# A change to a kernel

A Trainium2 kernel in raw Bass. Each change is traced through the code before it is run; then its result is given, and at the end why.

## The inputs

From the reference program:

~~~python
D_MODEL = 2048
BATCH = 1
SEQ = 256
DEPTH = 1
CHUNK = 64
HG_HEADS = 8
HG_DK = 128
HG_DV = 128
HG_WIDTH = HG_HEADS * HG_DV
AT_HEADS = 16
AT_DH = 64
AT_WIDTH = AT_HEADS * AT_DH
LEFT_CHUNKS = 8
BAND = (LEFT_CHUNKS + 1) * CHUNK
REL_CLIP = 256
N_REL = 2 * REL_CLIP + 1
D_FF = 4 * D_MODEL
N_BRANCH = 2
EPS = 1e-6
D_IN = 4 * HG_WIDTH + 3 * AT_WIDTH + N_BRANCH * D_MODEL
SPLIT_POINTS = (HG_WIDTH, 2 * HG_WIDTH, 3 * HG_WIDTH, 4 * HG_WIDTH,
                4 * HG_WIDTH + AT_WIDTH, 4 * HG_WIDTH + 2 * AT_WIDTH, 4 * HG_WIDTH + 3 * AT_WIDTH)
N_META = 16
GRID_W = 64
Q_BLOCK = 128
HEAD_DIM = 128
MIX_WIDTH = D_MODEL
A_WIDTH = MIX_WIDTH // 2
A_HEADS = A_WIDTH // HEAD_DIM
A_KV_HEADS = 2
A_GROUP = A_HEADS // A_KV_HEADS
B_WIDTH = MIX_WIDTH - A_WIDTH
B_V_DIM = HEAD_DIM
B_QK_DIM = HEAD_DIM // 2
B_HEADS = B_WIDTH // B_V_DIM
ROPE_THETA = 10000.0
NORM_EPS = 1e-6
A_Q_COLS = A_HEADS * HEAD_DIM
A_KV_COLS = A_KV_HEADS * HEAD_DIM
A_GATE_COLS = A_WIDTH
def setup_inputs(seed=0):
    out = dict(first_inputs(seed))
    for name, value in second_inputs(seed + 1).items():
        if name != "x":
            out[name + "_2"] = value
    return out
def setup_inputs(seed=0):
    import zlib
    import numpy as np
    out = dict(_drawn_inputs(seed))
    spreads = {}
    factors = {'hg_norm_w': 6.973,
     'rel_bias': 6.157,
     'norm_mix_w': 4.584,
     'norm_mlp_w': 2.704,
     'q_norm_g_2': 8.0,
     'k_norm_g_2': 8.0,
     'lambda_q1_2': 3.106,
     'subln_g_2': 4.403,
     'post_norm_g_2': 3.845}
    for name, (base, spread) in spreads.items():
        noise = np.random.default_rng([zlib.crc32(name.encode()), seed]).standard_normal(out[name].shape)
        drawn = base * np.exp(spread * noise) if base else spread * noise
        out[name] = __import__('jax').numpy.asarray(drawn.astype(out[name].dtype))
    for name, factor in factors.items():
        out[name] = (out[name] * factor).astype(out[name].dtype)
    return out
~~~

## The kernel

This version passes the check below. Parts that the changes do not touch are left out, as marked.

~~~python
import math
from contextlib import ExitStack
import numpy as np
import concourse.bass as bass
from concourse import mybir
ACT = mybir.ActivationFunctionType
ALU = mybir.AluOpType
AX = mybir.AxisListType
F32 = mybir.dt.float32
F32R = mybir.dt.float32r
P = 128
D = 2048
T = 256
NT = T // P
META = 16
TM = T + META
KT = D // P
HG = 8
AH = 16
DH = 64
N_REL = 513
REL_CLIP = 256
H2 = 8
# ... lines 24 to 26 left out
CW = 512
CK = 2
NC = KT // CK
SLOTS = 4
LEAD = 4
C_IN = 0
G_IN = 22
C_BR = C_IN + G_IN * NC
C_OUT = C_BR + 4 * NC
C_FF = C_OUT + 4 * NC
QUARTERS = 4
C_IN2 = C_FF + QUARTERS * 8 * NC
# ... lines 39 to 42 left out
SETS_BEFORE_2 = (G_IN + 8 + 4 + 32) // 2
# ... lines 44 to 48 left out
B_UNITS = H2 * NT
UNITS = 2 * B_UNITS
# ... lines 51 to 57 stand in the diff
    if 0 <= pos < B_UNITS:
        return pos
# ... lines 60 to 62 left out
def program(nc, x, w_in, lb_logits, hg_norm_w, rel_bias, w_branch_a, w_branch_b, w_out, norm_mix_w,
# ... lines 64 to 66 left out
    with ExitStack() as ctx:
        def sb(name, shape, dt=F32):
            return ctx.enter_context(nc.sbuf_tensor(name, shape, dt))
        def sem(name):
            return ctx.enter_context(nc.semaphore(name))
        raw = sb("raw", [P, SLOTS, CK, CW])
        whi = sb("whi", [P, SLOTS, CK, CW], F32R)
        wlo = sb("wlo", [P, SLOTS, CK, CW], F32R)
        xhi = sb("xhi", [P, KT, TM], F32R)
        xlo = sb("xlo", [P, KT, TM], F32R)
        ident = sb("ident", [P, P])
        ones = sb("ones", [P, P])
# ... lines 79 to 84 stand in the diff
        gvec = sb("gvec", [P, 4])
        subg = sb("subg", [P, 1])
        lamv = sb("lamv", [P, 4, DH])
        lams = sb("lams", [P, 8])
        eps_t = sb("eps_t", [P, 1])
        ss = sb("ss", [P, 16])
        sq = sb("sq", [P, 3, NT, 4])
        rstd = sb("rstd", [P, 16])
# ... lines 93 to 99 left out
        ps = ctx.enter_context(nc.psum_tensor("ps", [P, 8, 512], F32))
        def at(name, kib, shape, dt=F32):
            with ExitStack() as tmp:
                if kib:
                    tmp.enter_context(nc.sbuf_tensor(name + "_pad", [P, int(kib * 256)], F32))
                return tmp.enter_context(nc.sbuf_tensor(name, shape, dt))
        x_nat = at("x_nat", 32, [P, NT, D])
        meta_nat = at("meta_nat", 80, [META, D])
        junk = at("junk", 72, [P, D])
# ... lines 109 to 114 stand in the diff
        aq = at("aq", 32, [P, HG, T])
        ak = at("ak", 40, [P, HG, T])
        av = at("av", 48, [P, NT, AH * DH])
# ... lines 118 to 135 left out
        prob_t = at("prob_t", 112.5, [P, 2, 3 * P])
        part_a = at("part_a", 88, [P, 4, T])
# ... lines 138 to 143 stand in the diff
        fin_w = at("fin_w", 80, [P, D])
        kb = at("kb", 0, [P, H2, TM])
        qb = at("qb", 8.5, [P, H2, T])
        v_nat = at("v_nat", 17, [P, 10, NT, P])
# ... lines 148 to 156 stand in the diff
        qg = at("qg", 96, [P, 4, TM])
        qsq = at("qsq", 100.25, [P, 4, TM])
        qrot = at("qrot", 104.5, [P, 4, TM])
        p2 = at("p2", 108.75, [P, 4, 2, TM])
        ob2 = at("ob2", 0, [P, H2, T])
# ... lines 162 to 171 left out
        pe_done = sem("pe_done")
        set_free = [sem(f"set_free{i}") for i in range(2)]
        kvb_free = sem("kvb_free")
        x_in = [sem("x_in0"), sem("x_in1")]
        ident_in, mixw_in, c_in, meta_in = [sem(n) for n in ("ident_in", "mixw_in", "c_in", "meta_in")]
        mask_in, h_in, finw_in, postw_in = [sem(n) for n in ("mask_in", "h_in", "finw_in", "postw_in")]
        rel_in = [sem("rel_in0"), sem("rel_in1")]
        rel_ready = sem("rel_ready")
        n_ss, n_sum, n_sd, n_rs, n_un0, n_un1, n_tr, n_hi = [sem(n) for n in (
# ... lines 181 to 186 stand in the diff
        m_ss, m_sd, m_un, m_tr, m_hi, meta_ready, m_w = [sem(n) for n in ("m_ss", "m_sd", "m_un", "m_tr", "m_hi", "meta_ready", "m_w")]
        e_sig = sem("e_sig")
        dve_step = sem("dve_step")
        sp_turn = sem("sp_turn")
        hg_s, hg_m, hg_acc, hg_q, hg_k, hg_g = [sem(n) for n in ("hg_s", "hg_m", "hg_acc", "hg_q", "hg_k", "hg_g")]
        hg_o, hg_os, hg_o2, hg_ss, hg_sd, hg_rs, hg_t, hg_y, hg_hi, ya_ready = [sem(n) for n in (
# ... lines 193 to 198 left out
        nr_ev, nr_ss, nr_sd, nr_rs, nr_rot, nr_sin, nr_cos, nr_done = [sem(n) for n in (
            "nr_ev", "nr_ss", "nr_sd", "nr_rs", "nr_rot", "nr_sin", "nr_cos", "nr_done")]
# ... lines 201 to 211 left out
        def pset(s):
            return ps[:, 2 * s:2 * s + 2, :].rearrange("p b (x c) -> p (b x) c", x=2)
        misc = ps[:, 4:8, :]
        def spread(a, *dims):
            return bass.AP(a.tensor, a.offset, [list(a.ap[0])] + [list(d) for d in dims])
        def row_all(w, n):
            return bass.AP(w.tensor, w.offset, [[0, P], [1, n]])
        def set_needs():
            n = [SETS_BEFORE_2 + 3] * 2
            need = {}
            for j in range(5, G_IN2):
                s = (j - 5) % 2
                need[j] = n[s]
                n[s] += 1
                if j == 5:
# ... lines 227 to 232 stand in the diff
            def chunk(c0, k, src):
                if not isinstance(c0, int) or c0 + k >= SLOTS:
                    sp.wait_ge(wlo_ready, c0 + k - SLOTS + 1)
                    sp.sem_inc(sp_turn, 1)
                sp.dma_start(raw[:, k % SLOTS], src).then_inc(raw_in[k % SLOTS], 16)
            def rows(w, k, cols):
                return w[:, CK * k:CK * k + CK, cols]
# ... lines 240 to 276 left out
        def _(pe):
            mm = nc.tensor.matmul
            def chunk_t(c0, k, kt0, xh, xl, outs, n, first, last, shared=True):
                pe.wait_ge(wlo_ready, c0 + k + 1)
                for j in range(CK):
                    kt = kt0 + j
                    for b in range(4):
                        cols = slice(b * P, (b + 1) * P)
                        for i, (w, v) in enumerate(((whi, xh), (whi, xl), (wlo, xh))):
                            start = first and j == 0 and i == 0 and (b % 2 == 0 or not shared)
                            ins = mm(outs[b], w[:, k % SLOTS, j, cols], v[:, kt, 0:n], start=start,
                                     stop=last and j == CK - 1 and i == 2, skip_group_check=True)
                ins.then_inc(pe_done, 1)
            def chunk_n(c0, k, kt0, xh, xl, s, first, last):
                pe.wait_ge(wlo_ready, c0 + k + 1)
                for j in range(CK):
                    kt = kt0 + j
                    for t in range(NT):
                        toks = slice(t * P, (t + 1) * P)
                        for i, (v, w) in enumerate(((xh, whi), (xh, wlo), (xl, whi))):
                            ins = mm(ps[:, 2 * s + t, :], v[:, kt, toks], w[:, k % SLOTS, j, :],
                                     start=first and j == 0 and i == 0,
                                     stop=last and j == CK - 1 and i == 2, skip_group_check=True)
# ... lines 300 to 312 stand in the diff
                                                  normed[:, t, kt * P:(kt + 1) * P], ident[:])
                    if kt % 2 == 1:
                        ins.then_inc(n_tr, 1)
            def turn_meta():
                pe.wait_ge(m_un, 1)
                for kt in range(KT):
                    ins = nc.tensor.transpose(ps[:, 3, kt * META:(kt + 1) * META],
# ... lines 320 to 326 stand in the diff
                    pe.wait_ge(hg_q, level)
                if level > 1:
                    pe.wait_ge(hg_k, level - 1)
                if level < LEVELS - 1:
                    for i in range(HG * NT):
                        hd, toks = i // NT, slice((i % NT) * P, (i % NT + 1) * P)
                        ins = mm(misc[:, i // 4, (i % 4) * P:(i % 4 + 1) * P], kr[:, hd, toks],
                                 qp[:, hd, toks], start=True, stop=True)
                else:
                    for hd in range(HG):
                        ins = mm(misc[:, hd // 4, (hd % 4) * P:(hd % 4 + 1) * P], kr[:, hd, 0:P],
# ... lines 338 to 415 left out
            with pe.Fori(0, 4) as n:
                c0 = C_BR + NC * n
                for s, (yh, yl) in enumerate(((ya_hi, ya_lo), (yb_hi, yb_lo))):
                    pe.wait_ge(set_free[s], G_IN // 2 + n)
                    if s == 1:
# ... lines 421 to 451 stand in the diff
                else:
                    pe.wait_ge(vt_c[b % 2], (b - 4) // 2 + 1)
                o = ps[:, 4 + b % 4, :]
                nc.tensor.transpose(o[:, 0:P], v_t[:, b, 0:P], ident[:])
                nc.tensor.transpose(o[:, P:T], v_t[:, b, P:T], ident[:])
                nc.tensor.transpose(o[0:META, T:T + P], v_t[:, b, T:TM], ident[:]).then_inc(vt_t[b % 2], 1)
            def rope_squares(n, s):
                pe.wait_ge(nr_ev, 2 * n + 1)
                if n == 0:
                    pe.wait_ge(set_free[0], SETS_BEFORE_2 + 3)
                    pe.wait_ge(set_free[1], SETS_BEFORE_2 + 3)
                for i in range(2):
                    src = qsq[:, i, :] if n == 0 else qsq[:, 2 * i:2 * i + 2, 0:T]
                    w = TM if n == 0 else 2 * T
                    ins = mm(ps[:, 2 * s + i, 0:w], ones[:], src, start=True, stop=True)
# ... lines 467 to 472 stand in the diff
                    ins = mm(ps[:, 2 * s + i, 0:w], turn[:], src, start=True, stop=True)
                ins.then_inc(nr_rot, 1)
            def scores(u):
                hd, t = divmod(u % B_UNITS, NT)
# ... lines 477 to 532 left out
            pe.wait_ge(c_in, 16 * N_CONST)
            for j in range(G_IN2):
                c0 = C_IN2 + NC * j
                kv = j < 5
                if kv and j % 2 == 0:
                    for s in range(2):
# ... lines 539 to 544 stand in the diff
                else:
                    s = (j - 5) % 2
                    pe.wait_ge(set_free[s], need2[j])
# ... lines 548 to 553 stand in the diff
                        values_turn(2 * (k - 1))
                        values_turn(2 * (k - 1) + 1)
                    for n, jn in enumerate((5, 8, 9)):
                        if j == jn and k == 1:
                            rope_squares(n, (1, 0, 1)[n])
                        if j == jn and k == 4:
# ... lines 560 to 565 stand in the diff
                    for k in range(NC):
                        mixer = 1 if k < NC // 2 else 0
                        pe.wait_ge((ya2_ready, yb2_ready)[mixer], 1 + k % (NC // 2) // 2)
                        chunk_n(C_OUT2 + 2 * NC * i + NC * s, k, CK * (k % (NC // 2)), yt_hi[mixer], yt_lo[mixer],
                                s, k == 0, k == NC - 1)
        @block.scalar
        def _(act):
            f = nc.scalar.activation
            def split_hi(c0, k):
                act.wait_ge(raw_in[k % SLOTS], 4 * c0 + 16 * (k // SLOTS + 1))
                if not isinstance(c0, int) or c0 + k >= SLOTS:
                    act.wait_ge(pe_done, c0 + k - SLOTS + 1)
# ... lines 578 to 592 stand in the diff
                act.wait_ge(x_in[t], 16)
                for i in range(4):
                    cols = slice(i * CW, (i + 1) * CW)
# ... lines 596 to 602 stand in the diff
                act.wait_ge(meta_in, 16)
                act.wait_ge(n_hi, KT)
                f(junk[0:META, :], meta_nat[:], ACT.Square, accum_out=ss[0:META, 8:9]).then_inc(m_ss, 1)
                act.wait_ge(m_ss, 1)
                f(ss[0:META, 8:9], ss[0:META, 8:9], ACT.Sqrt, bias=eps_t[0:META], scale=1.0 / D).then_inc(m_sd, 1)
# ... lines 608 to 611 left out
            def sigmoid(dst, s, done):
                f(dst, pset(s), ACT.Sigmoid).then_inc(done, 1)
# ... lines 614 to 682 left out
            with act.Fori(0, 4) as n:
                for k in range(NC):
# ... lines 685 to 705 stand in the diff
                    dst = (ya_hi, yb_hi)[g // 2]
                    f(dst[:, 4 * (g % 2):4 * (g % 2) + 4, :], relu2[:], ACT.Copy).then_inc(up_hi, 1)
# ... lines 708 to 751 stand in the diff
                f(v_meta[:, b, :], ps[0:META, 4 + b % 4, T:T + P], ACT.Copy).then_inc(vt_c[1], 1)
            def rope_root(n, s):
                act.wait_ge(nr_ss, n + 1)
                if n == 0:
                    dst, src = qsq[:, 0:2, :], ps[:, 2 * s:2 * s + 2, 0:TM]
                else:
                    dst, src = qsq[:, :, 0:T], pset(s)
# ... lines 759 to 775 left out
            def side(pos):
# ... lines 777 to 780 left out
                if POS_BN < pos <= POS_BN + 4:
                    i = pos - POS_BN - 1
                    act.wait_ge(bn_ss, i + 1)
                    f(obr[:, 2 * i:2 * i + 2, :], ps[:, 4 + i, :].rearrange("p (x c) -> p x c", x=2), ACT.Sqrt,
                      bias=eps_t[:], scale=1.0 / P).then_inc(bn_sd, 1)
            def y_upper(mixer, i, src, ready, done):
                act.wait_ge(ready, i + 1)
                f(yt_hi[mixer][:, 4 * i:4 * i + 4, :], src[:, 4 * i:4 * i + 4, :], ACT.Copy).then_inc(done, 1)
# ... lines 789 to 794 stand in the diff
                        if j == jn and k == 2:
                            rope_root(n, (1, 0, 1)[n])
# ... lines 797 to 817 left out
        def _(dve):
            tt, ts, stt = nc.vector.tensor_tensor, nc.vector.tensor_scalar, nc.vector.scalar_tensor_tensor
            steps = [0]
            def own(ins):
                steps[0] += 1
                ins.then_inc(dve_step, 1)
                dve.wait_ge(dve_step, steps[0])
# ... lines 825 to 841 stand in the diff
            nc.vector.memset(eps_t[:], EPS).then_inc(setup, 1)
# ... lines 843 to 849 stand in the diff
                dve.wait_ge(c_in, 16 * N_CONST)
                own(tt(lbs[:, 0], lbt[:, 0], lbt[:, 1], ALU.max))
                own(tt(lbt[:, 0], lbt[:, 0], lbs[:, 0], ALU.subtract))
                tt(lbt[:, 1], lbt[:, 1], lbs[:, 0], ALU.subtract).then_inc(lb_max, 1)
# ... lines 854 to 859 stand in the diff
                own(nc.vector.reciprocal(rstd[0:META, 8:9], ss[0:META, 8:9]))
                ts(meta_nat[:], meta_nat[:], rstd[0:META, 8:9], None, ALU.mult).then_inc(m_un, 1)
                dve.wait_ge(lb_exp, 1)
                own(tt(lbs[:, 1], lbe[:, 0], lbe[:, 1], ALU.add))
# ... lines 864 to 981 left out
            with dve.Fori(0, 4) as n:
                c0 = C_BR + NC * n
# ... lines 984 to 986 left out
                tt(part_a[:], pset(0), gates[:, bass.ds(4 * n, 4), :], ALU.mult).then_inc(set_free[0], 1)
                for k in range(4, 8):
                    split_lo(c0, LEAD + k)
                dve.wait_ge(pe_done, c0 + 8)
                tt(part_b[:], pset(1), gates[:, bass.ds(4 * n + 16, 4), :], ALU.mult).then_inc(set_free[1], 1)
                dve.wait_ge(br_hi, n + 1)
# ... lines 993 to 1014 stand in the diff
                    tt(dl[:, bs, :], relu2[:], dh[:, bs, :], ALU.subtract).then_inc(up_ready, 1)
# ... lines 1016 to 1043 stand in the diff
                nc.vector.tensor_copy(v_meta[:, b, :], ps[0:META, 4 + b % 4, T:T + P]).then_inc(vt_c[0], 1)
            def rope_inverse(n, i):
                dve.wait_ge(nr_sd, n + 1)
                v = qsq[:, i:i + 1, :] if n == 0 else qsq[:, 2 * i:2 * i + 2, 0:T]
                nc.vector.reciprocal(v, v).then_inc(nr_rs, 1)
            def rope_sin(n, s):
                dve.wait_ge(nr_rot, n + 1)
                if n == 0:
                    tt(qrot[:, 0:2, :], ps[:, 2 * s:2 * s + 2, 0:TM], spread(sin_t[:], [0, 2], [1, TM]),
# ... lines 1053 to 1065 stand in the diff
                hd, t = divmod(u % B_UNITS, NT)
                dve.wait_ge(u_s, u + 1)
# ... lines 1068 to 1094 left out
            def side(pos):
# ... lines 1096 to 1101 left out
                if POS_BN + 1 < pos <= POS_BN + 5:
                    i = pos - POS_BN - 2
                    dve.wait_ge(bn_sd, i + 1)
                    nc.vector.reciprocal(obr[:, 2 * i:2 * i + 2, :], obr[:, 2 * i:2 * i + 2, :]).then_inc(bn_rs, 1)
            def y_lower(mixer, i, src, upper, ready):
                dve.wait_ge(upper, i + 1)
                tt(yt_lo[mixer][:, 4 * i:4 * i + 4, :], src[:, 4 * i:4 * i + 4, :],
                   yt_hi[mixer][:, 4 * i:4 * i + 4, :], ALU.subtract).then_inc(ready, 1)
# ... lines 1110 to 1118 stand in the diff
                    for n, jn in enumerate((5, 8, 9)):
                        if j == jn and k in (3, 4):
# ... lines 1121 to 1151 left out
        def _(pool):
# ... lines 1153 to 1156 left out
            small = [
# ... lines 1158 to 1160 left out
                (gvec[:, 1:2], q_norm_g_2[0].rearrange("(p k) -> p k", k=1)),
                (gvec[:, 2:3], k_norm_g_2[0].rearrange("(p k) -> p k", k=1)),
                (gvec[:, 3:4], subln_g_2[0].rearrange("(p k) -> p k", k=1)),
                (lamv[:, 0], row_all(lambda_q1_2, DH)), (lamv[:, 1], row_all(lambda_k1_2, DH)),
# ... lines 1165 to 1170 stand in the diff
            assert len(small) == N_CONST
            load(meta_nat[:], meta_tokens_2).then_inc(meta_in, 16)
            for dst, src in small:
                load(dst, src).then_inc(c_in, 16)
            load(masks[:], level_masks).then_inc(mask_in, 16)
            def level_add(level, i):
                pool.wait_ge(hg_m, 2 * level + i + 1)
                half = slice(8 * i, 8 * i + 8)
# ... lines 1179 to 1224 left out
            with pool.Fori(0, 4) as n:
                pool.wait_ge(set_free[1], G_IN // 2 + n + 1)
                tt(both[:], part_a[:], part_b[:], ALU.add).then_inc(br_m, 1)
            pool.wait_ge(br_ready, 4)
            load(fin_w[:], row_all(norm_final_w, D)).then_inc(finw_in, 16)
            with pool.Fori(0, QUARTERS) as q:
# ... lines 1231 to 1236 stand in the diff
                nb = 2 if n == 0 else 4
                dst = ka[:] if n == 0 else qa[:, 4 * (n - 1):4 * n, :]
                v, r, q = qg[:, 0:nb, 0:w], qrot[:, 0:nb, 0:w], qsq[:, 0:nb, 0:w]
                tt(v, v, spread(cos_t[:], [0, nb], [1, w]), ALU.mult).then_inc(nr_cos, 1)
# ... lines 1241 to 1281 left out
    col = np.concatenate([np.arange(T) % 64, np.zeros(META, int)]).astype(f32)
    ang = np.stack([row[:, None] * inv_freq, col[:, None] * inv_freq]).astype(f32)
    half = np.concatenate([ang[0], ang[0], ang[1], ang[1]], axis=1).T
# ... lines 1285 to 1309 left out
~~~

## The check

Each version is built for the chip and then run in the instruction-level simulator with its race detector on. The run must end, and the outputs must be finite and agree with the reference within bounds. A version can fail by a data race, a semaphore race, a deadlock, NaN or inf, wrong values, a read of memory that it has not written, or a refusal by the build. The simulator fills memory that was never written with NaN and refuses most reads of bytes that still belong to an earlier tile.

## Change 1, to the kernel above

~~~diff
--- before.py
+++ after.py
@@ -51,7 +51,7 @@
 POS_BN = 23
 POS_A = 28
 LAMBDA_INIT = 0.8 - 0.6 * math.exp(-0.3 * 0)
-N_CONST = 16
+N_CONST = 17
 E_STEP = {g: n for n, g in enumerate([0, 1, 2, 3, 6, 7])}
 N_E1 = len(E_STEP)
 def unit_at(pos):
@@ -79,6 +79,7 @@
         mix_w = sb("mix_w", [P, KT])
         mlp_w = sb("mlp_w", [P, KT])
         pre_w = sb("pre_w", [P, KT])
+        fin_k = sb("fin_k", [P, KT])
         lbt = sb("lbt", [P, 2, HG])
         lbe = sb("lbe", [P, 2, HG])
         lbs = sb("lbs", [P, 4, HG])
@@ -109,6 +110,7 @@
         junk_b = at("junk_b", 108, [P, D])
         junk3 = at("junk3", 56, [P, D])
         junk3_b = at("junk3_b", 64, [P, D])
+        junk_out = at("junk_out", 100, [P, D])
         meta_t = at("meta_t", 88, [P, KT, META])
         qp = at("qp", 16, [P, HG, T])
         v_hg = at("v_hg", 24, [P, NT, HG * P])
@@ -138,6 +140,8 @@
         part_b = at("part_b", 92, [P, 4, T])
         both = at("both", 96, [P, 4, T])
         h = at("h", 32, [P, NT, D])
+        x2hi = at("x2hi", 48, [P, KT, T], F32R)
+        x2lo = at("x2lo", 64, [P, KT, T], F32R)
         normed = at("normed", 56, [P, NT, D])
         relu = at("relu", 88, [P, 4, T])
         relu2 = at("relu2", 96, [P, 4, T])
@@ -148,9 +152,11 @@
         v_meta = at("v_meta", 27, [META, 10, P])
         ka = at("ka", 48, [P, KV2, TM])
         qa = at("qa", 51, [P, H2, T])
-        v_t = at("v_t", 60, [P, 10, TM])
-        oa = at("oa", 60, [P, H2, T])
-        ob = at("ob", 68, [P, H2, T])
+        row_s = at("row_s", 59, [P, TM])
+        diag = at("diag", 76.5, [P, NT, P])
+        v_t = at("v_t", 60.25, [P, 10, TM])
+        oa = at("oa", 60.0625, [P, H2, T])
+        ob = at("ob", 68.0625, [P, H2, T])
         pt2 = at("pt2", 76.5, [P, 2, 3 * P])
         ga = at("ga", 80, [P, H2, T])
         gb = at("gb", 88, [P, H2, T])
@@ -181,6 +187,7 @@
             "n_ss", "n_sum", "n_sd", "n_rs", "n_un0", "n_un1", "n_tr", "n_hi")]
         x_ready = sem("x_ready")
         f_w, f_sq, f_un = sem("f_w"), sem("f_sq"), sem("f_un")
+        r_diag, r_mm, r_ready, nr_raw, g_raw = [sem(n) for n in ("r_diag", "r_mm", "r_ready", "nr_raw", "g_raw")]
         h_ready = sem("h_ready")
         setup = sem("setup")
         lb_max, lb_exp, lam_sum, lam_exp = [sem(n) for n in ("lb_max", "lb_exp", "lam_sum", "lam_exp")]
@@ -227,6 +234,11 @@
                     n[1] += 1
             return need, n
         need2, sets_before_out2 = set_needs()
+        out_free = [G_IN // 2 + 4 + n // 2 + 1 for n in range(4)]
+        down_free = [G_IN // 2 + 8 + 4 * (QUARTERS - 1) + g // 2 + 1 for g in range(4)]
+        def turned(n, i):
+            o = (i % 2) * T
+            return ps[:, 4 + 2 * (n % 2) + i // 2, o:o + T]
         block = ctx.enter_context(nc.Block())
         @block.sync
         def _(sp):
@@ -300,13 +312,24 @@
                 ins.then_inc(pe_done, 1)
             def blocks(s):
                 return [pset(s)[:, b, :] for b in range(4)]
-            def turn_normed(b):
+            def turn_group(b, n, freed):
+                pe.wait_ge(set_free[n % 2], freed)
+                if n >= 2:
+                    pe.wait_ge(x_ready, KT * b + 4 * n - 4)
+                for i in range(4):
+                    kt = 4 * n + i
+                    for t in range(NT):
+                        ins = nc.tensor.transpose(turned(n, i)[:, t * P:(t + 1) * P],
+                                                  h[:, t, kt * P:(kt + 1) * P], ident[:])
+                    if i % 2 == 1:
+                        ins.then_inc(n_tr, 1)
+            def turn_normed():
                 for kt in range(KT):
                     if kt % 4 == 0:
-                        pe.wait_ge(n_un0, 4 * b + kt // 4 + 1)
-                        pe.wait_ge(n_un1, 4 * b + kt // 4 + 1)
+                        pe.wait_ge(n_un0, kt // 4 + 1)
+                        pe.wait_ge(n_un1, kt // 4 + 1)
                     if kt >= 8 and kt % 2 == 0:
-                        pe.wait_ge(x_ready, KT * b + kt - 6)
+                        pe.wait_ge(x_ready, kt - 6)
                     for t in range(NT):
                         o = (kt % 2) * T + t * P
                         ins = nc.tensor.transpose(ps[:, 4 + (kt % 8) // 2, o:o + P],
@@ -320,7 +343,7 @@
                                               meta_nat[:, kt * P:(kt + 1) * P], ident[0:META, 0:META])
                 ins.then_inc(m_tr, 1)
             pe.wait_ge(ident_in, 16)
-            turn_normed(0)
+            turn_normed()
             def level_scores(level):
                 pe.wait_ge(hg_m, 2 * level) if level else None
                 if level:
@@ -421,31 +444,36 @@
                         pe.wait_ge(at_y, AH // 2)
                     for k in range(NC // 2):
                         chunk_t(c0, NC // 2 * s + k, CK * k, yh, yl, blocks(s), T, k == 0, k == NC // 2 - 1)
-            with pe.Fori(0, 2) as i:
-                for s in range(2):
-                    pe.wait_ge(set_free[s], G_IN // 2 + 4 + i)
-                    for k in range(NC):
+            for n in range(4):
+                pe.wait_ge(set_free[n % 2], G_IN // 2 + 4 + n // 2)
+                for k in range(NC):
+                    if n == 0:
                         pe.wait_ge(br_ready, k // 2 + 1)
-                        chunk_n(C_OUT + 2 * NC * i + NC * s, k, CK * k, xhi, xlo, s, k == 0, k == NC - 1)
-            turn_normed(1)
-            def quarter(q):
+                    if n >= 1 and k == 2:
+                        turn_group(1, n - 1, out_free[n - 1])
+                    chunk_n(C_OUT + NC * n, k, CK * k, xhi, xlo, n % 2, k == 0, k == NC - 1)
+            def quarter(q, first=False, last=False):
                 c0 = C_FF + 8 * NC * q
                 for g in range(4):
                     pe.wait_ge(set_free[g % 2], G_IN // 2 + 6 + 4 * q + g // 2)
                     for k in range(NC):
-                        if g == 0:
+                        if first and g == 0:
+                            if k == 2:
+                                turn_group(1, 3, out_free[3])
                             pe.wait_ge(x_ready, KT + CK * (k + 1))
-                        chunk_t(c0 + NC * g, k, CK * k, xhi, xlo, blocks(g % 2), T, k == 0, k == NC - 1)
+                        chunk_t(c0 + NC * g, k, CK * k, x2hi, x2lo, blocks(g % 2), T, k == 0, k == NC - 1)
                 for g in range(4):
                     pe.wait_ge(set_free[g % 2], G_IN // 2 + 8 + 4 * q + g // 2)
                     for k in range(NC):
                         pe.wait_ge(up_ready, 4 * q + k // 2 + 1)
                         uh, ul = (ya_hi, ya_lo) if k < NC // 2 else (yb_hi, yb_lo)
+                        if last and g >= 1 and k == 2:
+                            turn_group(2, g - 1, down_free[g - 1])
                         chunk_n(c0 + 4 * NC + NC * g, k, CK * (k % (NC // 2)), uh, ul, g % 2, k == 0, k == NC - 1)
-            with pe.Fori(0, QUARTERS - 1) as q:
+            quarter(0, first=True)
+            with pe.Fori(1, QUARTERS - 1) as q:
                 quarter(q)
-            quarter(QUARTERS - 1)
-            turn_normed(2)
+            quarter(QUARTERS - 1, last=True)
             def values_turn(b):
                 if b < 4:
                     pe.wait_ge(kvb_free, 2)
@@ -467,6 +495,7 @@
                 ins.then_inc(nr_ss, 1)
             def rope_turn_halves(n, s):
                 pe.wait_ge(nr_sd, n + 1)
+                pe.wait_ge(nr_ev, 2 * n + 2)
                 for i in range(2):
                     src = qg[:, i, :] if n == 0 else qg[:, 2 * i:2 * i + 2, 0:T]
                     w = TM if n == 0 else 2 * T
@@ -539,6 +568,8 @@
                         pe.wait_ge(set_free[s], SETS_BEFORE_2 + j // 2)
                     outs = [ps[:, b, 0:TM] for b in range(4)]
                 elif kv:
+                    if j == 1:
+                        pe.wait_ge(r_ready, 1)
                     if j == 3:
                         pe.wait_ge(kvb_free, 1)
                     outs = [ps[:, 4 + b, 0:TM] for b in range(4)]
@@ -548,6 +579,8 @@
                     outs = blocks(s)
                 for k in range(NC):
                     if j == 0:
+                        if k == 2:
+                            turn_group(2, 3, down_free[3])
                         pe.wait_ge(x_ready, 2 * KT + CK * (k + 1))
                     chunk_t(c0, k, CK * k, xhi, xlo, outs, TM if kv else T, k == 0, k == NC - 1, shared=not kv)
                     if j == 5 and 1 <= k <= 5:
@@ -560,6 +593,11 @@
                             rope_turn_halves(n, (1, 0, 1)[n])
                     if j >= J_B:
                         side(NC * (j - J_B) + k)
+                if j == 0:
+                    pe.wait_ge(r_diag, NT)
+                    for t in range(NT):
+                        ins = mm(ps[:, 4, t * P:(t + 1) * P], ones[:], diag[:, t, :], start=True, stop=True)
+                    ins.then_inc(r_mm, 1)
             with pe.Fori(0, 2) as i:
                 for s in range(2):
                     pe.wait_ge(set_free[s], sets_before_out2[s] + i)
@@ -578,15 +616,22 @@
                 f(whi[:, k % SLOTS], raw[:, k % SLOTS], ACT.Copy).then_inc(whi_ready, 1)
             def square(part, n, src, junk_, t, done):
                 f(junk_, src, ACT.Square, accum_out=sq[:, part, t, n:n + 1]).then_inc(done, 1)
-            def norm(b, src, w, col):
+            def row_root(b, col):
                 act.wait_ge(n_sum, b + 1)
                 f(ss[:, col:col + 2], ss[:, col:col + 2], ACT.Sqrt, bias=eps_t[:], scale=1.0 / D).then_inc(n_sd, 1)
-                act.wait_ge(n_rs, b + 1)
+            def turned_upper(b, n, dst, w):
+                for i in range(4):
+                    kt = 4 * n + i
+                    act.wait_ge(n_tr, KT // 2 * b + kt // 2 + 1)
+                    f(dst[:, kt, 0:T], turned(n, i), ACT.Copy, scale=w[:, kt:kt + 1]).then_inc(n_hi, 1)
+            def norm(src, w):
+                row_root(0, 0)
+                act.wait_ge(n_rs, 1)
                 for i in range(4):
                     cols = slice(i * CW, (i + 1) * CW)
-                    f(normed[:, 1, cols], src[:, 1, cols], ACT.Copy, scale=rstd[:, col + 1:col + 2]).then_inc(n_un1, 1)
+                    f(normed[:, 1, cols], src[:, 1, cols], ACT.Copy, scale=rstd[:, 1:2]).then_inc(n_un1, 1)
                 for kt in range(KT):
-                    act.wait_ge(n_tr, KT // 2 * b + kt // 2 + 1)
+                    act.wait_ge(n_tr, kt // 2 + 1)
                     f(xhi[:, kt, 0:T], ps[:, 4 + (kt % 8) // 2, (kt % 2) * T:(kt % 2) * T + T], ACT.Copy,
                       scale=w[:, kt:kt + 1]).then_inc(n_hi, 1)
             for t in range(NT):
@@ -596,7 +641,7 @@
                     square(0, i, x_nat[:, t, cols], junk[:, cols] if t == 0 else junk_b[:, cols], t, n_ss)
             act.wait_ge(setup, 1)
             act.wait_ge(mixw_in, 16)
-            norm(0, x_nat, mix_w, 0)
+            norm(x_nat, mix_w)
             for k in range(LEAD):
                 split_hi(C_IN, k)
             def start_meta():
@@ -685,21 +730,35 @@
                     split_hi(C_BR + NC * n, LEAD + k)
                 act.wait_ge(br_m, n + 1)
                 f(xhi[:, bass.ds(4 * n, 4), 0:T], both[:], ACT.Copy).then_inc(br_hi, 1)
-            def h_squares(part, n, free, done):
+            def h_squares(n, free, done, into):
                 act.wait_ge(set_free[n % 2], free)
                 for t in range(NT):
                     cols = slice(n * CW, (n + 1) * CW)
-                    square(part, n, h[:, t, cols], (junk, junk_b)[t][:, cols], t, done)
+                    square(1, n, h[:, t, cols], (into, junk_b)[t][:, cols], t, done)
+            def scaled_squares(n):
+                act.wait_ge(f_w, n + 1)
+                for t in range(NT):
+                    cols = slice(n * CW, (n + 1) * CW)
+                    square(2, n, h[:, t, cols], (junk3, junk3_b)[t][:, cols], t, n_ss)
             for n in range(4):
                 for k in range(NC):
                     split_hi(C_OUT + NC * n, LEAD + k)
-                h_squares(1, n, G_IN // 2 + 4 + n // 2 + 1, n_ss)
-            norm(1, h, mlp_w, 2)
-            def quarter(q, last):
+                    if n >= 1 and k == 0:
+                        h_squares(n - 1, out_free[n - 1], n_ss, junk_out)
+                    if n >= 1 and k == 1:
+                        turned_upper(1, n - 1, x2hi, mlp_w)
+            def quarter(q, first=False, last=False):
                 c0 = C_FF + 8 * NC * q
                 for g in range(4):
                     for k in range(NC):
                         split_hi(c0 + NC * g, LEAD + k)
+                        if first and g == 0:
+                            if k == 0:
+                                h_squares(3, out_free[3], n_ss, junk_out)
+                            if k == 1:
+                                turned_upper(1, 3, x2hi, mlp_w)
+                            if k == 5:
+                                row_root(1, 2)
                     act.wait_ge(pe_done, c0 + NC * (g + 1))
                     f(relu[:], pset(g % 2), ACT.Relu).then_inc(set_free[g % 2], 1)
                     act.wait_ge(up_sq, 4 * q + g + 1)
@@ -708,44 +767,34 @@
                 for g in range(4):
                     for k in range(NC):
                         split_hi(c0 + 4 * NC + NC * g, LEAD + k)
-                    if last:
-                        h_squares(1, g, G_IN // 2 + 8 + 4 * q + g // 2 + 1, f_sq)
-                        act.wait_ge(f_w, g + 1)
-                        for t in range(NT):
-                            cols = slice(g * CW, (g + 1) * CW)
-                            square(2, g, h[:, t, cols], (junk3, junk3_b)[t][:, cols], t, n_ss)
-            with act.Fori(0, QUARTERS - 1) as q:
-                quarter(q, False)
-            quarter(QUARTERS - 1, True)
-            act.wait_ge(f_un, 1)
-            f(ss[:, 4:6], ss[:, 4:6], ACT.Sqrt, bias=eps_t[:], scale=1.0 / D).then_inc(f_un, 1)
-            norm(2, h, pre_w, 6)
+                        if last and g >= 1:
+                            if k == 0:
+                                h_squares(g - 1, down_free[g - 1], f_sq, junk)
+                            if k == 1:
+                                turned_upper(2, g - 1, xhi, fin_k)
+                            if k == 4:
+                                scaled_squares(g - 1)
+            quarter(0, first=True)
+            with act.Fori(1, QUARTERS - 1) as q:
+                quarter(q)
+            quarter(QUARTERS - 1, last=True)
             def evac_in2(j):
-                act.wait_ge(pe_done, C_IN2 + NC * (j + 1))
-                if j in (0, 2):
-                    for s in range(2):
-                        dst = kb if j == 0 else v_t
-                        f(dst[:, (0 if j == 0 else 0) + 2 * s:2 * s + 2, :], ps[:, 2 * s:2 * s + 2, 0:TM],
-                          ACT.Copy).then_inc(set_free[s], 1)
-                elif j in (1, 3):
-                    dst = kb if j == 1 else v_t
-                    f(dst[:, 4:8, :], ps[:, 4:8, 0:TM], ACT.Copy).then_inc(kvb_free, 1)
-                elif j == 4:
-                    f(qg[:, 0:2, :], ps[:, 0:2, 0:TM], ACT.Copy, scale=gvec[:, 2:3]).then_inc(nr_ev, 1)
-                    f(qsq[:, 0:2, :], ps[:, 0:2, 0:TM], ACT.Square).then_inc(set_free[0], 1)
-                    f(v_t[:, 8:10, :], ps[:, 2:4, 0:TM], ACT.Copy).then_inc(set_free[1], 1)
-                elif j in (5, 6):
-                    s = (j - 5) % 2
-                    f(qb[:, 4 * s:4 * s + 4, :], pset(s), ACT.Copy, scale=DH ** -0.5).then_inc(set_free[s], 1)
+                if j == 4:
+                    act.wait_ge(set_free[0], SETS_BEFORE_2 + 3)
+                    f(qsq[:, 0:2, :], qg[:, 0:2, :], ACT.Square).then_inc(nr_ev, 1)
+                    act.wait_ge(nr_ev, 1)
+                    f(qg[:, 0:2, :], qg[:, 0:2, :], ACT.Copy, scale=gvec[:, 2:3]).then_inc(nr_ev, 1)
                 elif j in (7, 8):
                     n = j - 6
-                    act.wait_ge(nr_done, n)
-                    f(qg[:, :, 0:T], pset(n - 1), ACT.Copy, scale=gvec[:, 1:2]).then_inc(nr_ev, 1)
-                    f(qsq[:, :, 0:T], pset(n - 1), ACT.Square).then_inc(nr_ev, 1)
-                else:
-                    g = (j - 9)
+                    act.wait_ge(nr_raw, n)
+                    f(qsq[:, :, 0:T], qg[:, :, 0:T], ACT.Square).then_inc(nr_ev, 1)
+                    act.wait_ge(nr_ev, 2 * n + 1)
+                    f(qg[:, :, 0:T], qg[:, :, 0:T], ACT.Copy, scale=gvec[:, 1:2]).then_inc(nr_ev, 1)
+                elif j >= 9:
+                    g = j - 9
                     dst = gb if g < 2 else ga
-                    sigmoid(dst[:, 4 * (g % 2):4 * (g % 2) + 4, :], g % 2, e_sig)
+                    act.wait_ge(g_raw, g + 1)
+                    f(pset(g % 2), dst[:, 4 * (g % 2):4 * (g % 2) + 4, :], ACT.Sigmoid).then_inc(e_sig, 1)
             def values_copy(b):
                 act.wait_ge(vt_t[1], b // 2 + 1)
                 f(v_nat[:, b, :, :], ps[:, 4 + b % 4, 0:T].rearrange("p (t c) -> p t c", t=2), ACT.Copy)
@@ -789,6 +838,18 @@
             for j in range(G_IN2):
                 for k in range(NC):
                     split_hi(C_IN2 + NC * j, LEAD + k)
+                    if j == 0:
+                        if k == 0:
+                            h_squares(3, down_free[3], f_sq, junk)
+                        if k == 1:
+                            turned_upper(2, 3, xhi, fin_k)
+                        if k == 2:
+                            scaled_squares(3)
+                        if k == 3:
+                            act.wait_ge(f_un, 1)
+                            f(ss[:, 4:6], ss[:, 4:6], ACT.Sqrt, bias=eps_t[:], scale=1.0 / D).then_inc(f_un, 1)
+                        if k == 4:
+                            row_root(2, 6)
                     if j == 5 and 2 <= k <= 6:
                         values_copy(2 * (k - 2) + 1)
                     for n, jn in enumerate((5, 8, 9)):
@@ -825,17 +886,21 @@
             def split_lo(c0, k):
                 dve.wait_ge(whi_ready, c0 + k + 1)
                 tt(wlo[:, k % SLOTS], raw[:, k % SLOTS], whi[:, k % SLOTS], ALU.subtract).then_inc(wlo_ready, 1)
-            def norm(b, src, w, col):
-                dve.wait_ge(n_sd, b + 1)
-                nc.vector.reciprocal(rstd[:, col:col + 2], ss[:, col:col + 2]).then_inc(n_rs, 1)
-                norm_tail(b, src, w, col)
-            def norm_tail(b, src, w, col):
-                dve.wait_ge(n_rs, b + 1)
+            def turned_lower(b, n, dst, hi, w):
+                for i in range(4):
+                    kt = 4 * n + i
+                    dve.wait_ge(n_hi, KT * b + kt // 2 * 2 + 2)
+                    stt(out=dst[:, kt, 0:T], in0=turned(n, i), scalar=w[:, kt:kt + 1], in1=hi[:, kt, 0:T],
+                        op0=ALU.mult, op1=ALU.subtract).then_inc(x_ready, 1)
+            def norm(src, w):
+                dve.wait_ge(n_sd, 1)
+                nc.vector.reciprocal(rstd[:, 0:2], ss[:, 0:2]).then_inc(n_rs, 1)
+                dve.wait_ge(n_rs, 1)
                 for i in range(4):
                     cols = slice(i * CW, (i + 1) * CW)
-                    ts(normed[:, 0, cols], src[:, 0, cols], rstd[:, col:col + 1], None, ALU.mult).then_inc(n_un0, 1)
+                    ts(normed[:, 0, cols], src[:, 0, cols], rstd[:, 0:1], None, ALU.mult).then_inc(n_un0, 1)
                 for kt in range(KT):
-                    dve.wait_ge(n_hi, KT * b + kt // 2 * 2 + 2)
+                    dve.wait_ge(n_hi, kt // 2 * 2 + 2)
                     stt(out=xlo[:, kt, 0:T], in0=ps[:, 4 + (kt % 8) // 2, (kt % 2) * T:(kt % 2) * T + T],
                         scalar=w[:, kt:kt + 1], in1=xhi[:, kt, 0:T], op0=ALU.mult,
                         op1=ALU.subtract).then_inc(x_ready, 1)
@@ -843,7 +908,7 @@
             own(nc.vector.memset(ones[:], 1.0))
             dve.wait_ge(n_ss, 8)
             nc.vector.tensor_reduce(ss[:, 0:2], sq[:, 0], AX.X, ALU.add).then_inc(n_sum, 1)
-            norm(0, x_nat, mix_w, 0)
+            norm(x_nat, mix_w)
             for k in range(LEAD):
                 split_lo(C_IN, k)
             def start_small():
@@ -854,6 +919,7 @@
                 own(tt(lamv[:, 0], lamv[:, 0], lamv[:, 1], ALU.mult))
                 own(tt(lamv[:, 2], lamv[:, 2], lamv[:, 3], ALU.mult))
                 nc.vector.tensor_reduce(lams[:, 0:2], lamv[:, 0:4:2, :], AX.X, ALU.add).then_inc(lam_sum, 1)
+                own(tt(fin_k[:], fin_k[:], pre_w[:], ALU.mult))
                 own(ts(subg[:], gvec[:, 3:4], 1.0 - LAMBDA_INIT, None, ALU.mult))
             def start_meta():
                 dve.wait_ge(m_sd, 1)
@@ -993,22 +1059,30 @@
                 tt(xlo[:, bass.ds(4 * n, 4), 0:T], both[:], xhi[:, bass.ds(4 * n, 4), 0:T],
                    ALU.subtract).then_inc(br_ready, 1)
             dve.wait_ge(h_in, 16)
-            with dve.Fori(0, 2) as i:
-                for s in range(2):
-                    c0 = C_OUT + 2 * NC * i + NC * s
-                    for k in range(NC):
-                        split_lo(c0, LEAD + k)
-                    dve.wait_ge(pe_done, c0 + NC)
-                    hv = h[:, :, bass.ds(2 * CW * i + CW * s, CW)]
-                    tt(hv, hv, ps[:, 2 * s:2 * s + 2, :], ALU.add).then_inc(set_free[s], 1)
-            dve.wait_ge(n_ss, 16)
-            nc.vector.tensor_reduce(ss[:, 2:4], sq[:, 1], AX.X, ALU.add).then_inc(n_sum, 1)
-            norm(1, h, mlp_w, 2)
-            def quarter(q, last):
+            for n in range(4):
+                c0, s = C_OUT + NC * n, n % 2
+                for k in range(NC):
+                    split_lo(c0, LEAD + k)
+                    if n >= 1 and k == 1:
+                        turned_lower(1, n - 1, x2lo, x2hi, mlp_w)
+                dve.wait_ge(pe_done, c0 + NC)
+                hv = h[:, :, n * CW:(n + 1) * CW]
+                tt(hv, hv, ps[:, 2 * s:2 * s + 2, :], ALU.add).then_inc(set_free[s], 1)
+            def quarter(q, first=False, last=False):
                 c0 = C_FF + 8 * NC * q
                 for g in range(4):
                     for k in range(NC):
                         split_lo(c0 + NC * g, LEAD + k)
+                        if first and g == 0:
+                            if k == 1:
+                                turned_lower(1, 3, x2lo, x2hi, mlp_w)
+                            if k == 4:
+                                dve.wait_ge(n_ss, 16)
+                                nc.vector.tensor_reduce(ss[:, 2:4], sq[:, 1], AX.X, ALU.add).then_inc(n_sum, 1)
+                            if k == 6:
+                                dve.wait_ge(n_sd, 2)
+                                own(nc.vector.reciprocal(rstd[:, 2:4], ss[:, 2:4]))
+                                own(tt(rstd[:, 14:16], rstd[:, 2:4], rstd[:, 2:4], ALU.mult))
                     dve.wait_ge(up_hi, 4 * q + g + 1)
                     dh, dl = ((ya_hi, ya_lo), (yb_hi, yb_lo))[g // 2]
                     bs = slice(4 * (g % 2), 4 * (g % 2) + 4)
@@ -1016,28 +1090,40 @@
                 for g in range(4):
                     for k in range(NC):
                         split_lo(c0 + 4 * NC + NC * g, LEAD + k)
+                        if last and g >= 1 and k == 1:
+                            turned_lower(2, g - 1, xlo, xhi, fin_k)
                     dve.wait_ge(pe_done, c0 + 4 * NC + NC * (g + 1))
-                    hv = h[:, :, g * CW:(g + 1) * CW]
-                    tt(hv, hv, ps[:, 2 * (g % 2):2 * (g % 2) + 2, :], ALU.add).then_inc(set_free[g % 2], 1)
-                    if last:
-                        if g == 0:
-                            dve.wait_ge(finw_in, 16)
-                        dve.wait_ge(f_sq, 2 * (g + 1))
-                        tt(hv, hv, spread(fin_w[:, g * CW:(g + 1) * CW], [0, NT], [1, CW]), ALU.mult).then_inc(f_w, 1)
-            with dve.Fori(0, QUARTERS - 1) as q:
-                quarter(q, False)
-            quarter(QUARTERS - 1, True)
-            nc.vector.tensor_reduce(ss[:, 4:6], sq[:, 1], AX.X, ALU.add).then_inc(f_un, 1)
-            dve.wait_ge(n_ss, 24)
-            own(nc.vector.tensor_reduce(ss[:, 6:8], sq[:, 2], AX.X, ALU.add))
-            dve.wait_ge(f_un, 2)
-            own(nc.vector.reciprocal(rstd[:, 4:6], ss[:, 4:6]))
-            own(tt(ss[:, 6:8], ss[:, 6:8], rstd[:, 4:6], ALU.mult))
-            tt(ss[:, 6:8], ss[:, 6:8], rstd[:, 4:6], ALU.mult).then_inc(n_sum, 1)
-            dve.wait_ge(n_sd, 3)
-            own(nc.vector.reciprocal(rstd[:, 12:14], ss[:, 6:8]))
-            tt(rstd[:, 6:8], rstd[:, 12:14], rstd[:, 4:6], ALU.mult).then_inc(n_rs, 1)
-            norm_tail(2, h, pre_w, 6)
+                    for t in range(NT):
+                        hv = h[:, t, g * CW:(g + 1) * CW]
+                        ins = stt(out=hv, in0=ps[:, 2 * (g % 2) + t, :], scalar=rstd[:, 14 + t:15 + t], in1=hv,
+                                  op0=ALU.mult, op1=ALU.add)
+                    ins.then_inc(set_free[g % 2], 1)
+            quarter(0, first=True)
+            with dve.Fori(1, QUARTERS - 1) as q:
+                quarter(q)
+            quarter(QUARTERS - 1, last=True)
+            def row_scales(k):
+                if k == 3:
+                    dve.wait_ge(f_sq, 8)
+                    nc.vector.tensor_reduce(ss[:, 4:6], sq[:, 1], AX.X, ALU.add).then_inc(f_un, 1)
+                    dve.wait_ge(n_ss, 24)
+                    own(nc.vector.tensor_reduce(ss[:, 6:8], sq[:, 2], AX.X, ALU.add))
+                if k == 4:
+                    dve.wait_ge(f_un, 2)
+                    own(nc.vector.reciprocal(rstd[:, 4:6], ss[:, 4:6]))
+                    own(tt(ss[:, 6:8], ss[:, 6:8], rstd[:, 4:6], ALU.mult))
+                    tt(ss[:, 6:8], ss[:, 6:8], rstd[:, 4:6], ALU.mult).then_inc(n_sum, 1)
+                if k == 5:
+                    dve.wait_ge(n_sd, 3)
+                    own(nc.vector.reciprocal(rstd[:, 12:14], ss[:, 6:8]))
+                    own(tt(rstd[:, 6:8], rstd[:, 12:14], rstd[:, 4:6], ALU.mult))
+                    for t in range(NT):
+                        ts(diag[:, t, :], ident[:], rstd[:, 6 + t:7 + t], None, ALU.mult).then_inc(r_diag, 1)
+                if k == 6:
+                    dve.wait_ge(r_mm, 1)
+                    own(nc.vector.memset(row_s[:, T:TM], 1.0))
+                    own(nc.vector.tensor_copy(row_s[:, 0:T], ps[:, 4, 0:T]))
+                    dve.sem_inc(r_ready, 1)
             def values_copy(b):
                 dve.wait_ge(vt_t[0], b // 2 + 1)
                 nc.vector.tensor_copy(v_nat[:, b, :, :], ps[:, 4 + b % 4, 0:T].rearrange("p (t c) -> p t c", t=2))
@@ -1053,13 +1139,37 @@
                        ALU.mult).then_inc(set_free[s], 1)
                 else:
                     tt(qrot[:, :, 0:T], pset(s), spread(sin_t[:], [0, 4], [1, T]), ALU.mult).then_inc(set_free[s], 1)
+            def rows(n, w):
+                return spread(row_s[:], [0, n], [1, w])
             def evac_in2(j):
-                if j < 9:
+                dve.wait_ge(pe_done, C_IN2 + NC * (j + 1))
+                if j in (0, 2):
+                    for s in range(2):
+                        dst = (kb if j == 0 else v_t)[:, 2 * s:2 * s + 2, :]
+                        tt(dst, ps[:, 2 * s:2 * s + 2, 0:TM], rows(2, TM), ALU.mult).then_inc(set_free[s], 1)
+                    return
+                if j in (1, 3):
+                    dst = (kb if j == 1 else v_t)[:, 4:8, :]
+                    tt(dst, ps[:, 4:8, 0:TM], rows(4, TM), ALU.mult).then_inc(kvb_free, 1)
+                    return
+                if j == 4:
+                    tt(qg[:, 0:2, :], ps[:, 0:2, 0:TM], rows(2, TM), ALU.mult).then_inc(set_free[0], 1)
+                    tt(v_t[:, 8:10, :], ps[:, 2:4, 0:TM], rows(2, TM), ALU.mult).then_inc(set_free[1], 1)
+                    return
+                if j in (5, 6):
+                    s = (j - 5) % 2
+                    stt(out=qb[:, 4 * s:4 * s + 4, :], in0=pset(s), scalar=DH ** -0.5, in1=rows(4, T), op0=ALU.mult,
+                        op1=ALU.mult).then_inc(set_free[s], 1)
+                    return
+                if j in (7, 8):
+                    dve.wait_ge(nr_done, j - 6)
+                    tt(qg[:, :, 0:T], pset(j - 7), rows(4, T), ALU.mult).then_inc(nr_raw, 1)
                     return
                 g = j - 9
                 s, half = g % 2, slice(4 * (g % 2), 4 * (g % 2) + 4)
+                dst = (gb if g < 2 else ga)[:, half, :]
+                tt(dst, pset(s), rows(4, T), ALU.mult).then_inc(g_raw, 1)
                 dve.wait_ge(e_sig, N_E1 + g + 1)
-                dst = (gb if g < 2 else ga)[:, half, :]
                 stt(out=dst, in0=pset(s), scalar=subg[:] if g < 2 else 1.0, in1=dst, op0=ALU.mult,
                     op1=ALU.mult).then_inc(set_free[s], 1)
             def unit_max(u):
@@ -1110,9 +1220,12 @@
             for j in range(G_IN2):
                 for k in range(NC):
                     split_lo(C_IN2 + NC * j, LEAD + k)
-                    if j == 0 and k in (2, 4):
+                    if j == 0:
+                        if k == 1:
+                            turned_lower(2, 3, xlo, xhi, fin_k)
+                        row_scales(k)
+                    if j == 1 and k in (2, 4):
                         t = k // 2 - 1
-                        dve.wait_ge(n_un1, 12)
                         ts(h[:, t], h[:, t], rstd[:, 4 + t:5 + t], None, ALU.mult).then_inc(h_ready, 1)
                     if j == 5 and 2 <= k <= 6:
                         values_copy(2 * (k - 2))
@@ -1165,6 +1278,7 @@
                 (lamv[:, 2], row_all(lambda_q2_2, DH)), (lamv[:, 3], row_all(lambda_k2_2, DH)),
                 (mlp_w[:], norm_mlp_w[0].rearrange("(k p) -> p k", p=P)),
                 (pre_w[:], pre_norm_g_2[0].rearrange("(k p) -> p k", p=P)),
+                (fin_k[:], norm_final_w.rearrange("(k p) -> p k", p=P)),
                 (cos_t[:], rope_cos), (sin_t[:], rope_sin), (turn[:], rope_turn),
                 (dist[:], distance.rearrange("(t p) k -> p t k", p=P)),
             ]
@@ -1231,6 +1345,12 @@
                 for g in range(4):
                     pool.wait_ge(set_free[g % 2], G_IN // 2 + 6 + 4 * q + g // 2 + 1)
                     tt(relu2[:], relu[:], relu[:], ALU.mult).then_inc(up_sq, 1)
+            pool.wait_ge(finw_in, 16)
+            for g in range(4):
+                hv = h[:, :, g * CW:(g + 1) * CW]
+                pool.wait_ge(f_sq, 2 * (g + 1))
+                pool.wait_ge(n_tr, KT + 2 * (g + 1))
+                tt(hv, hv, spread(fin_w[:, g * CW:(g + 1) * CW], [0, NT], [1, CW]), ALU.mult).then_inc(f_w, 1)
             def rope(n):
                 pool.wait_ge(nr_rot, n + 1)
                 w = TM if n == 0 else T
~~~

### Trace

1. The diff in order.
- `N_CONST` 17; new `fin_k` [P,16]; `junk_out` at 100 KiB.
- `x2hi`/`x2lo` at 48/64; `row_s` at 59, `diag` at 76.5; `v_t`, `oa`, `ob` shifted.
- Five semaphores; `out_free`, `down_free`, `turned`.
- PE: `turn_group` on banks 4..7, unrolled OUT, `quarter` with x2 operands, `nr_ev` wait, row matmul into bank 4.
- ACT: squares and upper halves inside the chunk stream; `evac_in2` reduced; sigmoid into PSUM.
- DVE: `turned_lower`, row scales, all IN2 evacuations, `h` scaling moved to j=1.
- Pool: `fin_k` load, `fin_w` multiply.

2. Space and overlap. `qa` ends at 59. `row_s` is 272·4 = 1088 bytes, 59..60.0625, where `oa` begins; `oa` ends at 68.0625, where `ob` begins and runs to 76.0625. `v_t` is 10880 bytes, 60.25..70.875. `h` is 32..48, `x2hi` 48..64, `x2lo` 64..80, `fin_w` 80..88. `junk_out` 100..108 clears `relu2` (ends 100) and meets `junk_b` at 108. Resident growth is 64 bytes. These fit.

3. Counts for OUT. `set_free[s]` stands at 15 before OUT. PE waits 15,15,16,16; DVE increments once per n; `out_free` = 16,16,17,17. Quarter 0 waits 17, agreeing. `down_free` = 11+8+12+g//2+1 = 32,32,33,33, and `SETS_BEFORE_2` = 66/2 = 33. They agree.

4. Can the turned groups overwrite banks still being read? Group n uses banks 4,5 or 6,7. n=2 waits `x_ready` 16b+4, n=3 waits 16b+8, each the last read of the group two before. `turned_lower` follows `n_hi` for both columns of the bank, so ACT and DVE reads are ordered. For b=2, groups 0 and 1 follow the first quarter's `x_ready` 32. Closed.

5. Does the chunk ring deadlock in OUT? At n=1, ACT k=0 needs `pe_done` c0+1, then `set_free` from DVE's n=0 evacuation, whose splits needed ACT chunks already issued. ACT k=1 needs chunk 1 done; PE then transposes before chunk 2. Chunks 2 and 3 were split ahead. In quarter 0, n=3 follows the same path; DVE k=4 reduces after `n_ss` 16, ACT k=5 takes the root, DVE k=6 inverts after `n_sd` 2. No cycle. `Fori(1, QUARTERS - 1)` covers 1 and 2, with 0 and 3 unrolled.

6. Arithmetic of the MLP. The up projection sees unnormalised h times `mlp_w`; relu squared carries the inverse row scale squared, and `rstd[:, 14:16]` is that square. `stt` computes psum·scale + h. The reciprocal and square both pass through `own`. Only the second `stt` increments. The Trainium skill's PSUM page says VectorE queues are strict FIFO, and the code's `values_copy` also signals for a preceding Vector write through one later increment. Other uses of `rstd` 14:16 would be in omitted lines.

7. Last quarter buffers. `junk` 72..80, `junk3` 56..64 and `junk3_b` 64..72 overlap x2. PE's up reads are finished: `split_hi` at g=1, k=0 waits `pe_done` past them. `xhi` is rewritten from column 0 to T, while meta columns stay; its last branch readers were OUT chunks. Closed.

8. Pool against transposes. `f_w` follows `f_sq` 2(g+1) and `n_tr` 16+2(g+1). `n_tr` gives 8 per pass and 2 per group, so PE has read the unscaled block. `fin_k` = final weight × `pre_w` supplies both weights. It is loaded before `c_in` reaches 16·17, and the one added entry matches the constant. `norm_final_w` has no `[0]`; its rank is not printed, though a final norm has no depth axis in prospect.

9. Row scale chain at j=0. PE k=2 emits group 3. ACT k=0,1,2 yields `f_sq` 8, `n_hi`, then `n_ss` 24 after `f_w` 4. DVE k=3 gives `f_un` 1; ACT k=3 makes 2; DVE k=4 gives `n_sum` 3; ACT k=4 gives `n_sd` 3; DVE k=5 writes `diag`; DVE k=6 waits `r_mm`. PE needs chunks through 7 first, and DVE has already split through LEAD+6 = 10. `ones`×`diag` gives each token's scale on all partitions. No cycle.

10. Who owns `row_s` and `diag` bytes? `junk3` covers 59..60; DVE waited `n_ss` 24. `junk` covers 76.5; DVE waited `f_sq` 8. Bank 4 has been drained by `x_ready` 48 before the row matmul, and j=1 waits `r_ready`, sent after the `own` copy. `row_s[:, T:TM]` is 1.0, so normalised meta columns remain right.

11. IN2 counts. `set_free` goes 34, 35, 36 at j=0,2,4. ACT at j=4 waits 36. `nr_ev`: squares 1, scale 2; j=7 gives 3 and 4; j=8 gives 5 and 6. `rope_squares` waits 1,3,5; `rope_turn_halves` waits 2,4,6. `qg` is overwritten after `nr_done`, then `nr_raw` orders ACT.

12. Gates. Does the changed place of the sigmoid alter the product? Before: sigmoid in `dst`, raw in PSUM. Now scaled raw in `dst`, sigmoid in PSUM. The product is the same. `g_raw` orders ACT's PSUM write after DVE's read, `e_sig` orders the return, and fp32 writes by ScalarE are legal in PSUM. `stt` has only one PSUM input.

13. `h_ready` moves to j=1, k=2 and 4. The final `h` reads have finished through `n_ss` 24 and `n_hi`. Its consumer lies in omitted lines; a wait on the load queue placed within j=0 or early j=1 would stall, but nothing printed shows that.

14. No fault follows from printed lines. The riskiest new access is DVE's write of `row_s` over bytes of `x2hi` and `junk3`, closed by `dve.wait_ge(n_ss, 24)`. Next is the j=1 reuse of bank 4, closed by `pe.wait_ge(r_ready, 1)`. The remaining doubt is the unseen `h_ready` waiter and hidden columns or overlaps. The forecast is a pass.

Verdict before the run: it passes the check (chance of passing: 74 in 100).

### Result

The version passed the check. It also gave the right result on a Trainium2 chip.

## Why change 1 passed

A near version failed with a data race:

~~~text
PsumBankConflict: PSUM bank conflict (core 0): DVE READ(ps) and the earlier Activation READ(ps) both use PSUM bank 4, partitions 0-31, and nothing orders them: the earlier instruction is Activation instruction #354 and engine DVE is only synchronized with Activation instructions through #353.
Prior Instruction I-14315 : ACT Activation wait:S[n_tr]>=9 out=[dt.float32r@x2hi_set+256:[[4096, 128], [1, 256]]] in=[dt.float32@ps_set+2304:[[4096, 128], [1, 256]], 0, dt.float32@mlp_w_set+1:[[16, 128], [1, 1]], 0] func=ActivationFunctionType.Copy  update:S[n_hi]++1
[cut]
~~~

From that version to this one:

~~~diff
--- before.py
+++ after.py
@@ -890,5 +890,5 @@
                 for i in range(4):
                     kt = 4 * n + i
-                    dve.wait_ge(n_hi, KT * b + kt + 1)
+                    dve.wait_ge(n_hi, KT * b + kt // 2 * 2 + 2)
                     stt(out=dst[:, kt, 0:T], in0=turned(n, i), scalar=w[:, kt:kt + 1], in1=hi[:, kt, 0:T],
                         op0=ALU.mult, op1=ALU.subtract).then_inc(x_ready, 1)
@@ -1222,4 +1222,6 @@
                     split_lo(C_IN2 + NC * j, LEAD + k)
                     if j == 0:
+                        if k == 1:
+                            turned_lower(2, 3, xlo, xhi, fin_k)
                         row_scales(k)
                     if j == 1 and k in (2, 4):
~~~

The easiest place to break is the new `turned_lower`, which reads PSUM while ACT's `turned_upper` drains the same banks. `turned(n, i)` puts columns i = 0 and 1 in one bank, and 2 and 3 in the next. ACT adds one to `n_hi` per column. DVE waits `n_hi` for `KT * b + kt // 2 * 2 + 2`, so kt = 0 of pass 1 waits for 18: both ACT reads of bank 4 are complete and ACT has gone on to bank 5.

The near version waited for `KT * b + kt + 1`, or 17, which ACT meets after kt = 0 alone. The message names ACT's read at `ps_set+2304` = 4·512 + 256, bank 4, with output `x2hi_set+256`, which is kt = 1. DVE is synchronized through #353 and the unordered read is #354. Different columns do not help. The deciding rule is in the message and on the Trainium skill's PSUM page: two engines reading one bank and quadrant collide, reads against reads included. Later PE writes are held by `x_ready` 16b + 4 and 16b + 8.

The near version also lacked `turned_lower(2, 3, xlo, xhi, fin_k)`. `x_ready` would then end at 44 while PE waits for 46 at k = 6, likely a hang, not run.

The trace in hindsight. The forecast was right. Step 4 decided it: DVE "follows `n_hi` for both columns of the bank", which is the near version's fault closed. Step 14 ranks the `row_s` write as riskiest, while the near run shows the shared-bank read was the fragile one. Step 4 tests earlier users of banks 4 to 7 for pass 2 but not for groups 0 and 1 of pass 1; those users stand partly in left-out lines. Step 8 guesses the rank of `norm_final_w`. Steps 6 and 13 leave unseen users of `rstd` 14:16 and the `h_ready` waiter open. The simulator pass settles these doubts for the check, and the chip run gave the right result.

To carry over. When two engines drain transposes packed two to a PSUM bank, check that the second engine's wait counts every read the first makes in that bank, not only the read of its own columns.
